# A change to a kernel

A Trainium2 kernel in Tile. Each change is traced through the code before it is run; then its result is given, and at the end why.

## The reference

~~~python
import numpy as np
def setup_inputs():
    return {
        "x": np.random.randn(8192, 8192).astype(np.float32),
    }
def reference(x: np.ndarray) -> np.ndarray:
    a, b = np.split(x, 2, axis=-1)
    return a * (1 / (1 + np.exp(-b)))
import numpy as _np_drawn
_drawn = setup_inputs
def setup_inputs():
    _np_drawn.random.seed(32211537)
    return _drawn()
~~~

## The kernel

This version passes the check below.

~~~python
from contextlib import ExitStack
import concourse.bass as bass
import concourse.tile as tile
from concourse import mybir
from concourse._compat import with_exitstack
def _tiles(ctx, tc, x, out):
    nc = tc.nc
    P = nc.NUM_PARTITIONS
    DEP = mybir.DependencyInfo(mybir.DependencyClass.Sync, mybir.DependencyReason.DATA)
    fp32 = mybir.dt.float32
    SIG = mybir.ActivationFunctionType.Sigmoid
    n_rows, n_cols = x.shape
    half = n_cols // 2
    R = 2
    SLOTS = 2
    n_tiles = n_rows // (P * R)
    x_g = x.rearrange("(g p h r) m -> g h p (r m)", p=P, h=2, r=R)
    out_g = out.rearrange("(g p h r) m -> g h p (r m)", p=P, h=2, r=R)
    pool = ctx.enter_context(tc.tile_pool(name="io", bufs=1))
    xs = [pool.tile([P, R * n_cols], fp32, name=f"x_sb{k}") for k in range(SLOTS)]
    os = [pool.tile([P, R * half], fp32, name=f"o_sb{k}") for k in range(SLOTS)]
    whole = [(0, 8)]
    rows = [(0, 4), (4, 8)]
    cut = half // 16 * 3
    few_and_most = [(0, 8, 0, cut), (0, 8, cut, half)]
    fourths = [(k, k + 2, k % 4 * half // 4, (k % 4 + 2) * half // 4) for k in range(0, 8, 2)]
    loads = [whole] * n_tiles
    works = [few_and_most] * n_tiles
    stores = [whole] * n_tiles
    behind = [0] * n_tiles
    loads[0] = stores[0] = rows
    works[0] = works[-1] = fourths
    stores[-1] = [(0, 4), (4, 6), (6, 8)]
    behind[-1] = 1
    def meet(a, b):
        return a[0] < b[1] and b[0] < a[1]
    traced = [[] for _ in range(SLOTS)]
    load_of, mul_of, store_of = {}, {}, {}
    def place(i, ins, *needs):
        kept = {n.ins.name for n in needs}
        for e in traced[i % SLOTS]:
            if e.ins.name not in kept:
                tc.declare_no_dep(ins.ins, e.ins, reason="follows from the waits that are kept")
        traced[i % SLOTS].append(ins)
        tc.keep_in_program_order(ins)
        return ins
    def load(i):
        for lo, hi in loads[i]:
            c = slice(lo * n_cols // 4, hi * n_cols // 4)
            free = [m for w, m in mul_of.get(i - SLOTS, []) if meet(w, (lo, hi))]
            ins = nc.sync.dma_start(out=xs[i % SLOTS][:, c], in_=x_g[i // 2, i % 2, :, c])
            load_of.setdefault(i, []).append(((lo, hi), place(i, ins, *free)))
    def store(i, lo, hi):
        c = slice(lo * half // 4, hi * half // 4)
        ins = nc.scalar.dma_start(out=out_g[i // 2, i % 2, :, c], in_=os[i % SLOTS][:, c])
        done = [m for w, m in mul_of[i] if meet(w, (lo, hi))]
        store_of.setdefault(i, []).append(((lo, hi), place(i, ins, *done)))
    def work(i, lo, hi, near, far):
        rows = xs[i % SLOTS].rearrange("p (r h m) -> p r h m", r=R, h=2)
        packed = os[i % SLOTS].rearrange("p (r m) -> p r m", r=R)
        r, c = slice(lo // 4, (hi + 3) // 4), slice(near, far)
        b = rows[:, r, 1, c]
        landed = [s for w, s in load_of[i] if meet(w, (lo, hi))]
        gone = [s for w, s in store_of.get(i - SLOTS, []) if meet(w, (lo, hi))]
        by_sigmoid = 0 < i < n_tiles - 1
        needs = [*landed, *(gone if by_sigmoid else ())]
        sig = place(i, nc.scalar.activation(out=b, in_=b, func=SIG), *needs)
        engine = nc.gpsimd if far == cut and i > 1 else nc.vector
        mul = engine.tensor_mul(out=packed[:, r, c], in0=rows[:, r, 0, c], in1=b)
        if by_sigmoid:
            for s in gone:
                tc.add_manual_dep(sig.ins, s.ins.name, DEP, reason="frees the output slot")
        place(i, mul, sig, *(() if by_sigmoid else gone))
        mul_of.setdefault(i, []).append(((lo, hi), mul))
    for i in range(SLOTS):
        load(i)
    for i in range(n_tiles):
        due = list(stores[i])
        for k, piece in enumerate(works[i]):
            work(i, *piece)
            ready = works[i][k - behind[i]][1] if k >= behind[i] else 0
            while len(stores[i]) > 1 and k < len(works[i]) - 1 and due[0][1] <= ready:
                store(i, *due.pop(0))
        if i + SLOTS < n_tiles:
            load(i + SLOTS)
        for lo, hi in due:
            store(i, lo, hi)
def _launch_early(nc):
    SP = mybir.EngineType.SP
    entry, body = (b.instructions for b in nc.main_func.blocks[:2])
    load = next(i for i in body if i.engine == SP and i.opcode == "DMACopy")
    assert not load.sync_info.on_wait
    body.remove(load)
    where = next(k for k, i in enumerate(entry) if i.engine == SP and i.opcode == "Drain")
    entry.insert(where, load)
def _close_on_sync(nc):
    SP, POOL = mybir.EngineType.SP, mybir.EngineType.Pool
    ACT = mybir.EngineType.Activation
    block = nc.main_func.blocks[2].instructions
    waits = block[0]
    assert waits.engine == SP and waits.opcode == "Drain" and len(waits.sync_info.on_wait) > 1
    pool = [i for i in block if i.engine == POOL]
    drain1, gather1, release1, reset, clear, drain2, gather2, release2 = pool
    assert reset.is_reset_sema and clear.opcode == "ISA"
    others = [i for i in block[1:] if i.engine != POOL]
    arrive = [i for i in others[: len(others) // 2] if i.opcode == "Drain"]
    assert len(arrive) == 4
    body = nc.main_func.blocks[1].instructions
    last = [i for i in body if i.engine == ACT and i.opcode == "DMACopy"][-1].sync_info.on_update[0].id
    final = [w for w in waits.sync_info.on_wait if w.id == last]
    assert len(final) == 1
    def event(engine, wait, update=()):
        return mybir.InstEventSemaphore(
            name=nc.get_next_instruction_name(),
            engine=engine,
            debug=waits.debug,
            sync_info=mybir.SyncInfo(on_wait=[wait], on_update=list(update)),
        )
    n = len(block)
    for lo, hi in ((reset.reset_range_start, last), (last + 1, reset.reset_range_stop)):
        if lo < hi:
            nc.gpsimd.sem_clear(range(lo, hi))
    clears = block[n:]
    assert clears and all(i.opcode == "ISA" for i in clears)
    back = mybir.SyncUpdate(
        sync_type="semaphore",
        id=last,
        ant_name=final[0].ant_name,
        update_mode="sem-sub-imm",
        update_value=final[0].wait_value,
        update_reg=None,
    )
    block[:] = [
        *arrive,
        drain1,
        gather1,
        *(event(POOL, w) for w in waits.sync_info.on_wait if w.id != last),
        reset,
        *clears,
        drain2,
        event(SP, final[0], [back]),
    ]
@with_exitstack
def kernel_body(
    ctx: ExitStack,
    tc: tile.TileContext,
    x: bass.AP,
    out: bass.AP,
):
    nc = tc.nc
    with ExitStack() as pools:
        _tiles(pools, tc, x, out)
    tc.close()
    tc.compile()
    _launch_early(nc)
    _close_on_sync(nc)
_INS = ['x']
_OUTS = [((8192, 4096), 'float32')]
def kernel(**inputs):
    import numpy as _np
    import concourse.bacc as _bacc
    import concourse.tile as _tile
    from concourse import mybir as _mybir
    from concourse.bass_utils import run_bass_kernel_spmd as _run
    nc = _bacc.Bacc("TRN2", target_bir_lowering=False, num_devices=1)
    arrays, args = {}, []
    for name in _INS:
        a = _np.ascontiguousarray(inputs[name])
        if a.dtype.kind in "iu":
            a = a.astype(_np.int64)
        arrays[f"in_{name}_dram"] = a
        args.append(nc.dram_tensor(f"in_{name}_dram", a.shape, _mybir.dt.from_np(a.dtype), kind="ExternalInput").ap())
    for i, (shape, dtype) in enumerate(_OUTS):
        dt = _mybir.dt.from_np(_np.dtype(dtype))
        args.append(nc.dram_tensor(f"out_{i}_dram", shape, dt, kind="ExternalOutput").ap())
    with _tile.TileContext(nc) as tc:
        kernel_body(tc, *args)
    r = _run(nc, [arrays], core_ids=[0])
    got = tuple(r.results[0][f"out_{i}_dram"] for i in range(len(_OUTS)))
    return got[0]
~~~

## The check

Each version is built for the chip and then run in the instruction-level simulator with its race detector on. The run must end, and the outputs must be finite and agree with the reference within bounds. A version can fail by a data race, a semaphore race, a deadlock, NaN or inf, wrong values, a read of memory that it has not written, or a refusal by the build. The simulator fills memory that was never written with NaN and refuses most reads of bytes that still belong to an earlier tile. Tile gives a tile its slot at its first write; tiles of one tag take their slots in the order in which the code first writes them, while other ready work may be reordered; a deadlock over slots is found when the kernel is built.

## Change 1, to the kernel above

~~~diff
--- before.py
+++ after.py
@@ -13,6 +13,7 @@
     half = n_cols // 2
     R = 2
     SLOTS = 2
+    EDGE = 128
     n_tiles = n_rows // (P * R)
     x_g = x.rearrange("(g p h r) m -> g h p (r m)", p=P, h=2, r=R)
     out_g = out.rearrange("(g p h r) m -> g h p (r m)", p=P, h=2, r=R)
@@ -45,8 +46,12 @@
         tc.keep_in_program_order(ins)
         return ins
     def load(i):
+        if i == 1:
+            for c in (slice(0, EDGE), slice(EDGE, 2 * EDGE)):
+                ins = nc.scalar.dma_start(out=xs[i][:, c], in_=x_g[i // 2, i % 2, :, c])
+                load_of.setdefault(i, []).append(((0, 8), place(i, ins)))
         for lo, hi in loads[i]:
-            c = slice(lo * n_cols // 4, hi * n_cols // 4)
+            c = slice(2 * EDGE if i == 1 else lo * n_cols // 4, hi * n_cols // 4)
             free = [m for w, m in mul_of.get(i - SLOTS, []) if meet(w, (lo, hi))]
             ins = nc.sync.dma_start(out=xs[i % SLOTS][:, c], in_=x_g[i // 2, i % 2, :, c])
             load_of.setdefault(i, []).append(((lo, hi), place(i, ins, *free)))
@@ -70,7 +75,8 @@
         if by_sigmoid:
             for s in gone:
                 tc.add_manual_dep(sig.ins, s.ins.name, DEP, reason="frees the output slot")
-        place(i, mul, sig, *(() if by_sigmoid else gone))
+        edges = [s for _, s in load_of[i][:2]] if i == 1 and near == 0 else ()
+        place(i, mul, sig, *edges, *(() if by_sigmoid else gone))
         mul_of.setdefault(i, []).append(((lo, hi), mul))
     for i in range(SLOTS):
         load(i)
~~~

### Trace

1. The diff, hunk by hunk.
 - `EDGE = 128` is a new constant.
 - `load` for `i == 1` issues two DMAs on the ACT queue into `xs[1]` columns 0-127 and 128-255, appends both to `load_of[1]`, and starts the SP load of tile 1 at column 256.
 - In `work`, the multiply for `i == 1 and near == 0` also names the first two entries of `load_of[1]` as needs.

2. Coverage of `xs[1]`. `R * n_cols` is 16384. `loads[1]` is `whole`, so its loop runs once, with `hi * n_cols // 4` = 16384. The pieces [0,128), [128,256) and [256,16384) tile the row without overlap. Source and destination use the same `c`, and `x_g[0, 1]` is indexed as before. Dtypes match and 128 partitions are used. The runs are 512, 512 and 64512 bytes per partition, and no buffer grows. For `i == 3` the test `i == 1` is false, so slot 1 is then loaded whole.

3. Dropped dependencies among the loads. `traced[1]` is empty for the first edge. The second edge declares no dependency on the first, and the SP load declares none on either. Is a write-after-write lost? No: the three column ranges are disjoint.

4. Who waits for the edges? `works[1]` is (0,8,0,768) and (0,8,768,4096), since `cut` = 4096//16*3 = 768. The sigmoid reads and writes h=1: row 0 columns 4096-4863 and row 1 columns 12288-13055. These overlap the SP load only. `landed` lists all three loads, but being in `kept` only refrains from cancelling an edge; it does not create one. So the sigmoid cannot be relied on to wait for the edge DMAs.

5. Then the first multiply is the critical reader: `in0=rows[:, r, 0, c]` covers columns 0-767 and 8192-8959. With the old needs, the edge dependencies would be cancelled and a race would follow. Here `edges = [s for _, s in load_of[i][:2]] if i == 1 and near == 0 else ()` names exactly the two ACT loads, because they were appended before the SP load. Their overlap with `in0` is real, so both waits survive. The SP load reaches this multiply through `sig`, whose own overlap with that load is kept by `landed`.

6. Second piece: `near` is 768, so `edges` is empty. Its `in0` covers columns 768-4095 and 8960-12287, all from the SP load. The cancelled edges overlap nothing, and its sigmoid waits for the SP load.

7. Reuse of slot 1. `load(3)` overwrites columns 0-255. `free` holds both multiplies of tile 1, and the first finished only after both edge DMAs landed. The cancelled write-after-write edges are therefore covered transitively. Tile 31 uses slot 1 through the same chain, and `store(1)` still waits for both multiplies.

8. Can the extra DMAs upset semaphores? If the eight HWDGE processors are taken in turn (the printed lines do not show the assignment), the order is L0a 0, L0b 1, edges 2 and 3, L1 4, S0a 5, L2 6, S0b 7, L3 0, S1 1, L4 2, S2 3. L4 follows L3 on SP, and L3 waited for the multiplies of tile 1, which consumed lanes 2 and 3. S2 waits for the multiplies of tile 2, issued later on the engines that follow tile 1. A middle trip, L16 at 34 on lane 2, follows L12 at 26; L12 was consumed by the sigmoids of tile 12, whose multiplies freed the slot for L14. No lane gets two unordered increments.

9. Waits on the multiply: one ACT semaphore and two DMA semaphores. The sigmoid of tile 2 already needs one load and two stores. VectorE takes the tile 1 multiply because `i > 1` is false; both inputs are SBUF tensors over all partitions.

10. `_launch_early` picks the first SP `DMACopy`. The edges are on ACT and traced after load 0, so the pick is still the first half of tile 0, which has no wait.

11. `_close_on_sync` derives `last` from the last ACT `DMACopy`. There are now 70 DMAs, so under step 8's order the last one (69) sits on lane 5. The code takes the id and value from `final` and splits the clear range around it, with `if lo < hi` guarding the ends. The previous user of that lane is S27 at 61, which the sigmoid of tile 29 waited for. Nothing hard-codes an id.

12. Weighing: the riskiest new access is the first tile 1 multiply reading columns 0-255, which the sigmoid does not guard. It is closed by `place(i, mul, sig, *edges, ...)`. The residual doubt is the unseen lane assignment. The forecast is a pass.

Verdict before the run: it passes the check (chance of passing: 88 in 100).

### Result

The version passed the check. It also gave the right result on a Trainium2 chip.

## Why change 1 passed

A near version failed with a data race:

~~~text
RaceCondition: Single-core race (core 0)
READ(x_sb1_59) without proper synchronization with prior op WRITE(x_sb1_59) that updates DMAHW0_49 to 16, but this READ only waited on DMAHW0_49 >= 0. The prior op is SDMA packets on HWDGE queue of Activation (qActDynamicHW) engines 0,1,2,3,4,5,6,7,8,9,10,11,12,13,14,15 (#0 on engine 0).
Prior Instruction I-64 : ACT DMACopy out=[dt.float32@x_sb1_59_set:[[16384, 128], [1, 128]]] in=[dt.float32@in_x_dram_set+16384:[[32768, 128], [1, 128]]] queue=qActDynamicHW mode=Copy oob_is_err=True cce_op=AluOpType.bypass single_packet=False ant_dge_precooked=True  update:S[DMAHW0_49]+=16
[cut]
~~~

From that version to this one:

~~~diff
--- before.py
+++ after.py
@@ -76,5 +76,6 @@
             for s in gone:
                 tc.add_manual_dep(sig.ins, s.ins.name, DEP, reason="frees the output slot")
-        place(i, mul, sig, *(() if by_sigmoid else gone))
+        edges = [s for _, s in load_of[i][:2]] if i == 1 and near == 0 else ()
+        place(i, mul, sig, *edges, *(() if by_sigmoid else gone))
         mul_of.setdefault(i, []).append(((lo, hi), mul))
     for i in range(SLOTS):
~~~

The change could most easily break at the first multiply of tile 1. Its `in0=rows[:, r, 0, c]` covers columns 0-767 and 8192-8959, so it reads both 128-column ACT pieces. The sigmoid reads only the h=1 half, 4096-4863 and 12288-13055, which the SP load alone writes. Although `landed` lists the edge loads, `place` only refrains from cancelling those dependencies on the sigmoid; with no overlap there is none to keep. `sig` therefore says nothing about the ACT copies.

In the near version the multiply named only `sig`, so `tc.declare_no_dep` cancelled its real dependencies on both edges. The message shows an unguarded read of `x_sb1_59` against I-64, an ACT copy into the first 128 columns, with a wait on `DMAHW0_49 >= 0` instead of 16. The reader is cut off; it is likely this multiply. Here `edges` puts both copies into the needs, so the overlaps stay as waits. The second multiply starts at column 768 and needs neither.

The deciding rule, that a cancelled overlap needs another kept chain of waits, comes from the code and the message. The Trainium skill's DMA page supports it: data has landed only at the full semaphore count. This version also gave the right result on the chip.

The trace in hindsight. Steps 4 and 5 decided it: the sigmoid does not touch the edge bytes, and `edges` keeps the multiply's own waits. The near run confirms the race that step 5 predicted for the old needs.

Step 8 rests on a guess, stated as a condition. Its "edges 2 and 3" does not fit the message: in the near version, whose DMA lines are the same, the first edge copy updates `DMAHW0_49`. Its lane table is thus unreliable, and so is the "lane 5" of step 11. The counts hold: 35 loads and 35 stores make 70 DMAs. The pass settles the open doubt about lanes for this build, without showing the assignment. The column ranges in steps 2, 4, 5 and 6 recount correctly.

To carry over. When part of a load moves to separate DMAs in code that cancels tracked dependencies, check for each consumer which pieces its own operand overlaps; a need listed on an earlier instruction that does not touch those bytes adds no wait.
